# A change to a kernel

A Trainium2 kernel in raw Bass. Each change is traced through the code before it is run; then its result is given, and at the end why.

## The inputs

From the reference program:

~~~python
D_MODEL = 1024
BATCH = 1
SEQ = 256
DEPTH = 2
N_MIXERS = 2
MIX_WIDTH = 2 * D_MODEL
EPS = 1e-6
MEM_LEN = 256
MEM_HEADS = 4
MEM_WIDTH = MIX_WIDTH // 4
MEM_HEAD_DIM = MEM_WIDTH // MEM_HEADS
SSD_HEAD_DIM = 64
SSD_INNER = MIX_WIDTH - MEM_WIDTH
SSD_HEADS = SSD_INNER // SSD_HEAD_DIM
SSD_GROUPS = 4
SSD_HEADS_PER_GROUP = SSD_HEADS // SSD_GROUPS
SSD_STATE = 128
SSD_CONV = 4
SSD_CHUNK = 128
SSD_CONV_DIM = SSD_INNER + 2 * SSD_GROUPS * SSD_STATE
SSD_IN = SSD_INNER + SSD_CONV_DIM + SSD_HEADS + MEM_WIDTH
SB_HEAD_DIM = 128
SB_WIDTH = MIX_WIDTH - MEM_WIDTH
SB_HEADS = SB_WIDTH // SB_HEAD_DIM
SB_BLOCK = 128
SB_IN = 3 * SB_WIDTH + MEM_WIDTH
FFN_HIDDEN = ((-(-8 * D_MODEL // 3) + 255) // 256) * 256
N_SSD_LAYERS = (DEPTH + 1) // 2
N_SB_LAYERS = DEPTH // 2
kernel_name = "hybrid_ssd_stickbreak_memxattn_trunk"
~~~

The reference program's inputs, by name, type and shape:

~~~text
x: float32 [1, 256, 1024]
mem: float32 [1, 256, 1024]
mix_norm_g: float32 [2, 1024]
ffn_norm_g: float32 [2, 1024]
mem_norm_g: float32 [1024]
mem_w_kv: float32 [2, 1024, 1024]
mem_q_norm_g: float32 [2, 128]
mem_k_norm_g: float32 [2, 128]
ssd_w_in: float32 [1, 1024, 4632]
ssd_conv_w: float32 [1, 4, 2560]
ssd_conv_b: float32 [1, 2560]
ssd_dt_bias: float32 [1, 24]
ssd_a_log: float32 [1, 24]
ssd_d: float32 [1, 24]
ssd_norm_g: float32 [1, 1536]
ssd_w_out: float32 [1, 2048, 1024]
sb_w_in: float32 [1, 1024, 5120]
sb_q_norm_g: float32 [1, 128]
sb_k_norm_g: float32 [1, 128]
sb_w_out: float32 [1, 2048, 1024]
ffn_w_gate_up: float32 [2, 1024, 5632]
ffn_w_down: float32 [2, 2816, 1024]
~~~

## The kernel

This version passes the check below. Parts that the changes do not touch are left out, as marked.

~~~python
from contextlib import ExitStack
import concourse.bass as bass
from concourse import mybir
P = 128
SEQ, D, MEM = 256, 1024, 256
TOK = SEQ // P
KT = D // P
MIX = 2 * D
MEM_W = MIX // 4
MEM_HEADS = 4
INNER = MIX - MEM_W
GROUPS, STATE, HP = 4, 128, 64
HEADS = INNER // HP
HPG = HEADS // GROUPS
GW = INNER // GROUPS
CONV = 4
CONV_DIM = INNER + 2 * GROUPS * STATE
SB_HEADS = INNER // P
FFN = ((-(-8 * D // 3) + 255) // 256) * 256
EPS = 1e-6
FT = CONV_DIM // P
MT = MIX // P
HT = FFN // P
SCALE = float(P) ** -0.5
RING = 4
COLS = 512
UNIT_KT = 4
QM0 = INNER + CONV_DIM
DTQ = (HEADS + MEM_W) // 2
XB = INNER
IN0 = [("dtq0", QM0, DTQ), ("dtq1", QM0 + DTQ, DTQ),
       ("B", XB + INNER, COLS), ("C", XB + INNER + COLS, COLS),
       ("xs0", XB, COLS), ("xs1", XB + COLS, COLS), ("xs2", XB + 2 * COLS, COLS),
       ("km0", 0, COLS), ("vm0", MEM_W, COLS), ("km1", 0, COLS), ("vm1", MEM_W, COLS),
       ("z0", 0, COLS), ("z1", COLS, COLS), ("z2", 2 * COLS, COLS)]
IN1 = [("qm1", 3 * INNER, COLS)] + [(f"k{j}", INNER + j * COLS, COLS) for j in range(3)] + \
      [b for j in range(3) for b in ((f"q{j}", j * COLS, COLS), (f"v{j}", 2 * INNER + j * COLS, COLS))]
FFN_BLOCKS = FFN // 256
OUT0_ROWS = [12, 0, 14, 2, 4, 6, 8, 10]
OUT1_ROWS = [12, 14, 0, 2, 4, 6, 8, 10]
DOWN_ROWS = list(range(0, HT, 2))
# ... lines 42 to 49 left out
UNITS = U_DOWN1 + len(DOWN_ROWS)
U_SEG = 17
# ... lines 52 to 59 left out
GC = [(g, c) for g in range(GROUPS) for c in range(TOK)]
HEAD_NORMS = ["qm0", "km0", "km1", "qm1", "k0", "k1", "k2", "q0", "q1", "q2"]
PLAN = {u: [] for u in range(-1, UNITS)}
def _plan():
    def at(u, *steps):
        PLAN[u] += steps
    def block_end(name):
        names = [n for n, _, _ in IN0]
        if name in names:
            return U_IN0 + 2 * names.index(name) + 1
        return U_IN1 + 2 * [n for n, _, _ in IN1].index(name) + 1
    def input_transposes(u, p):
        at(u, *[("xT", p, t, h) for t in range(TOK) for h in range(2)])
    at(-1, ("par", 0))
    input_transposes(-1, 0)
    at(1, ("par", 1))
    at(2, ("dt",))
    at(5, ("cs",))
    at(6, ("memnorm",))
    at(8, ("csT",))
    at(5, ("hT", "qm0", 0), ("hT", "qm0", 1))
    for i, u in enumerate((6, 8, 10, 12, 14)):
        for h in range(2):
            at(u + h, ("xb", i, h))
            if i >= 3:
                continue
            at(u + h + 1, ("silu", i, h))
        if i == 0:
            at(7, ("memT", 0, 0), ("memT", 0, 1))
        elif i == 1:
# ... lines 90 to 108 left out
    def memory_attention(l, u_scores, u_p, u_o):
        for u, (hp, t) in zip(u_scores, [(0, 0), (0, 1), (1, 0), (1, 1)]):
            at(u, ("sc", l, hp, t))
            at(u + 1, ("pn", l, hp, t))
        for hp in range(2):
            at(u_p[2 * hp], ("pT", l, 2 * hp))
            at(u_p[2 * hp + 1], ("pT", l, 2 * hp + 1))
            at(u_o[hp], ("mo", l, hp))
        for steps in PLAN.values():
            if ("mo", l, 0) in steps and ("pT", l, 2) in steps:
                assert steps.index(("mo", l, 0)) < steps.index(("pT", l, 2))
# ... lines 120 to 148 left out
NO_BANK = ("gate", "silu", "seg", "segm", "pn", "dt", "memnorm", "sps", "zd", "hn")
EARLY, MIDDLE = ("seg", "pn", "zd", "sps", "hn"), ("segm",)
USES = {s: i for i, s in enumerate(s for u in sorted(PLAN) for s in PLAN[u] if s[0] not in NO_BANK)}
NAT = {"qm0": ("hT", "qm0", 1), "B": ("xb", 0, 1), "C": ("xb", 1, 1), "xs0": ("xb", 2, 1),
       "xs1": ("xb", 3, 1), "xs2": ("xb", 4, 1), "km0": ("hT", "km0", 1), "km1": ("hT", "km1", 1)}
NAT.update({n: ("hT", n, 1) for n in ("qm1", "k0", "k1", "k2", "q0", "q1", "q2")})
NAT_ORDER = list(NAT)
assert HEAD_NORMS == [n for n in NAT_ORDER if n[0] in "kq"]
CONV_TILES = [12, 16, 0, 4, 8]
def trunk(nc, x, mem, mix_norm_g, ffn_norm_g, mem_norm_g, mem_w_kv, mem_q_norm_g, mem_k_norm_g,
          ssd_w_in, ssd_conv_w, ssd_conv_b, ssd_dt_bias, ssd_a_log, ssd_d, ssd_norm_g, ssd_w_out,
          sb_w_in, sb_q_norm_g, sb_k_norm_g, sb_w_out, ffn_w_gate_up, ffn_w_down, out):
    F, R, I32 = mybir.dt.float32, mybir.dt.float32r, mybir.dt.int32
    ACT, ALU, AX = mybir.ActivationFunctionType, mybir.AluOpType, mybir.AxisListType
    ctx = ExitStack()
    with ctx:
        def sb(name, shape, dt=F):
            return ctx.enter_context(nc.sbuf_tensor(name, shape, dt))
        def under(specs):
            guards = [nc.sbuf_tensor(*s) for s in specs]
            made = [g.__enter__() for g in guards]
            for g in reversed(guards):
                g.__exit__(None, None, None)
            return made
        UW = UNIT_KT * COLS
        raw = under([(f"raw{i}", [P, UW], F) for i in range(RING)])
        lo = [sb(f"lo{i}", [P, UW], R) for i in range(RING)]
        hi = [sb(f"hi{i}", [P, UW], R) for i in range(RING)]
        aT_hi = sb("aT_hi", [P, KT, SEQ], R)
        aT_lo = sb("aT_lo", [P, KT, SEQ], R)
# ... lines 179 to 181 left out
        hg2 = sb("hg", [P, 2, 4, P])
        hg = [hg2[:, i] for i in range(2)]
# ... lines 184 to 187 left out
        ones = sb("ones", [P, P])
        tgt_r, ones_r = sb("tgt_r", [P, P], R), sb("ones_r", [P, P], R)
        ROWS_A, ROWS_B = 80 + 20 + 8, 16 + 12 + 6
        vrow = sb("vrow", [P, 3, P])
        vcol = sb("vcol", [P, ROWS_A + ROWS_B + 16])
# ... lines 193 to 196 left out
        def cols(n):
            taken[0] += n
            return small[:, taken[0] - n:taken[0]]
        bias_b, alog_b, d_b = cols(HEADS), cols(HEADS), cols(HEADS)
        dtv, dta, dt = cols(2 * HEADS), cols(2 * HEADS), cols(2 * HEADS)
        da, cs, ecs, dte = cols(2 * HEADS), cols(2 * HEADS), cols(HEADS), cols(HEADS)
# ... lines 203 to 225 left out
        mT_hi = sb("mT_hi", [P, KT, SEQ], R)
        mT_lo = sb("mT_lo", [P, KT, SEQ], R)
# ... lines 228 to 237 left out
        def qmT(l, h):
            return qmT0[:, h:h + 2, :] if l == 0 else hg[h // 2].rearrange("p (a b) t -> p a (b t)", a=2)
        acc = [[ctx.enter_context(nc.psum_tensor(f"acc{i}{j}", [P, COLS], F)) for j in range(2)]
               for i in range(2)]
        bank = [ctx.enter_context(nc.psum_tensor(f"bank{i}", [P, COLS], F)) for i in range(4)]
        cs_rows = nc.dram_tensor("cs_rows", (TOK * GROUPS, HPG * P), F, kind="Internal").ap()
        sems = {}
        def S(name):
            if name not in sems:
                sems[name] = ctx.enter_context(nc.semaphore(name))
            return sems[name]
        raw_landed = [S(f"raw_landed{i}") for i in range(RING)]
        hi_ready, lo_ready, unit_used = S("hi_ready"), S("lo_ready"), S("unit_used")
        acc_done = S("acc_done")
        acc_free = [S(f"acc_free{i}") for i in range(2)]
        bank_full = [S(f"bank_full{i}") for i in range(4)]
        bank_read = [S(f"bank_read{i}") for i in range(4)]
        def col_unit(w, c0, width, half):
            rows = w[half * UNIT_KT * P:(half + 1) * UNIT_KT * P, c0:c0 + width]
            return rows.rearrange("(t p) n -> p t n", p=P)
        def gate_up_unit(l, j, half):
            return [col_unit(ffn_w_gate_up[l], g * FFN + j * 256, 256, half) for g in range(2)]
        def row_unit(w, kt):
            return w[kt * P:(kt + 2) * P, :].rearrange("(t p) n -> p t n", p=P)
        SRC = []
        for name, c0, width in IN0:
# ... lines 264 to 272 left out
        LANDED = []
        for u, (src, _) in enumerate(SRC):
            LANDED.append((LANDED[u - RING] if u >= RING else 0) + 16 * (2 if isinstance(src, list) else 1))
        ENDS = {}
        for i, (name, _, width) in enumerate(IN0):
            ENDS[U_IN0 + 2 * i + 1] = ("block", A_IN0 + i, name, width)
        for i, (name, _, width) in enumerate(IN1):
# ... lines 280 to 286 left out
        for u in sorted(ENDS):
            kind, a = ENDS[u][:2]
            done_before[a] = total
            total += 3 if kind == "rows" else 1
        def wait_acc(eng, u, j, rows_j=None):
            kind, a = ENDS[u][:2]
            if j == (3 if kind == "rows" else 1):
                eng.wait_ge(unit_used, u + 1)
            else:
                eng.wait_ge(acc_done, done_before[a] + j + 1)
        ROWS_AT = [A_OUT0, A_DOWN0, A_OUT1, A_DOWN1]
        MODE = {}
# ... lines 299 to 307 left out
        def wait_acc_read(eng, a, j):
            eng.wait_ge(acc_free[a % 2], col_free[a] - TOK + j + 1)
        def T(step):
            return bank[USES[step] % 4]
        def wait_full(eng, step):
            eng.wait_ge(bank_full[USES[step] % 4], USES[step] // 4 + 1)
        def wait_read(eng, step):
            eng.wait_ge(bank_read[USES[step] % 4], USES[step] // 4 + 1)
        def filled(step, ins):
            ins.then_inc(bank_full[USES[step] % 4], 1)
        def read(step, ins):
            ins.then_inc(bank_read[USES[step] % 4], 1)
        BLOCK_ACC = {n: A_IN0 + i for i, (n, _, _) in enumerate(IN0)}
        BLOCK_ACC.update({n: A_IN1 + i for i, (n, _, _) in enumerate(IN1)})
        def natb(name):
            return nat[NAT_ORDER.index(name) % 2]
        def each(ap, n):
            return ap.unsqueeze(2).broadcast_to([P, ap.shape[1], n])
        def whole(ap, k):
            return ap.unsqueeze(1).broadcast_to([P, k, ap.shape[1]])
        def heads_of(c, g, n=HPG, first=0):
            at = c * HEADS + g * HPG + first
            return slice(at, at + n)
        def conv_w(j, ft):
            return vcol[:, j * FT + ft:j * FT + ft + 1]
        def conv_b(ft):
            return vcol[:, 80 + ft:81 + ft]
        MIX_G = ROWS_A + ROWS_B
        XT_GAIN = [MIX_G, ROWS_A, MIX_G + KT, ROWS_A + KT, 100]
        NORM_G = ROWS_A + 16
        MQ, MK, SQ_, SK_ = ROWS_A + 28, ROWS_A + 30, ROWS_A + 32, ROWS_A + 33
        def xt_index(step):
            if step[0] == "memT":
                return 4 + 2 * step[1] + step[2]
            _, p, t, h = step
            return (0 if p == 0 else 4 + 4 * p) + 2 * t + h
        def weights(h):
            c = slice(0, SEQ) if h % 2 == 0 else slice(SEQ, SEQ + P)
            return lsb[:, h // 2 % 2 * 2:h // 2 % 2 * 2 + 2, c]
        SC_ORDER = [(l, hp, t) for l in range(2) for hp in range(2) for t in range(TOK)]
        block = ctx.enter_context(nc.Block())
        @block.sync
        def _(sp):
            def x_in(t):
                for h in range(2):
                    c = slice(h * COLS, (h + 1) * COLS)
                    sp.dma_start(xr[:, t, c], x[0, t * P:(t + 1) * P, c]).then_inc(S(f"x_landed{t}{h}"), 16)
            def cs_out():
                wait_read(sp, ("csT",))
                sp.dma_start(cs_rows.rearrange("k (h t) -> (k h) t", h=HPG),
                             vrow[0:TOK * HEADS, 2, :]).then_inc(S("cs_rows_written"), 16)
            def decays_in(i):
                g, c = GC[i]
                sp.wait_ge(S("cs_rows_written"), 16)
                if i >= 3:
                    wait_full(sp, ("yd", *GC[i - 3]))
                k = c * GROUPS + g
                sp.dma_start(segs[i % 3].rearrange("p h t -> p (h t)"),
                             cs_rows[k:k + 1, :].broadcast_to([P, HPG * P])).then_inc(S(f"decays_landed{i % 3}"), 16)
            for u in range(UNITS):
                if u in (0, 2):
                    x_in(u // 2)
                if u == RING + 3:
                    for t in range(TOK):
                        sp.dma_start(memn[:, t, :], mem[0, t * P:(t + 1) * P, :]).then_inc(S("mem_landed"), 16)
                src, n = SRC[u]
                if u >= RING:
                    sp.wait_ge(unit_used, u - RING + 1)
                srcs = src if isinstance(src, list) else [src]
                dst = raw[u % RING][:, 0:n].rearrange("p (t g n) -> p t g n", t=srcs[0].shape[1], g=len(srcs))
                for g, part in enumerate(srcs):
                    sp.dma_start(dst[:, :, g, :], part).then_inc(raw_landed[u % RING], 16)
                if u == 8 + RING:
                    cs_out()
# ... lines 382 to 384 left out
        def _(pool):
            nc.gpsimd.memset(ones[:], 1.0).then_inc(S("ones_made"), 1)
            pool.wait_ge(S("ones_made"), 1)
            for m, op, cm, step in ((ident, ALU.is_equal, 1, -1), (tle, ALU.is_ge, -1, 1),
# ... lines 389 to 431 left out
            def diag_mask(v):
                return nc.gpsimd.tensor_tensor(v, v, whole(tlt[:], 2), ALU.mult)
# ... lines 434 to 452 left out
        def _(act):
            made = [0]
            def link(ins):
                made[0] += 1
                ins.then_inc(S("act_seq"), 1)
                act.wait_ge(S("act_seq"), made[0])
            def f(out_, in_, func=ACT.Copy, **k):
                return nc.scalar.activation(out_, in_, func, **k)
            act.dma_start(vrow[0:16, 2, :], mix_norm_g.rearrange("l (f p) -> (l f) p", p=P)).then_inc(S("gain_landed"), 16)
            act.preload_act_table_set("natural_log_exp_and_others")
            split_at = [0]
            def split_to(u):
                while split_at[0] < min(u, UNITS):
                    v = split_at[0]
                    n = SRC[v][1]
                    act.wait_ge(raw_landed[v % RING], LANDED[v])
                    f(hi[v % RING][:, 0:n], raw[v % RING][:, 0:n]).then_inc(hi_ready, 1)
                    split_at[0] += 1
            ssq_sums = [0]
            def sum_squares(p, src):
                i = ssq_sums[0]
                for t in range(TOK):
                    f(sq[:], src[:, t, :], ACT.Square, accum_out=ssq_x[:, t:t + 1]).then_inc(S("x_ssq"), 1)
                    act.wait_ge(S("x_ssq"), TOK * i + t + 1)
                ssq_sums[0] += 1
            def end_block(u, a, name, width):
                rs = rstd_x[4 if name[1:2] == "m" and name[0] in "kv" else (0 if u < U_OUT0 else 2)]
                if name == "dtq0":
                    act.wait_ge(S("rstd"), 1)
                if name == "km0":
                    act.wait_ge(S("rstd"), 2)
                if name == "qm1":
                    act.wait_ge(S("rstd"), 4)
                if name in NAT_ORDER and NAT_ORDER.index(name) >= 2:
                    wait_full(act, NAT[NAT_ORDER[NAT_ORDER.index(name) - 2]])
                for t in range(TOK):
                    wait_acc(act, u, t)
                    ps, r = acc[a % 2][t], rs[:, t:t + 1]
                    if name == "dtq0":
                        link(f(dtv[:, t * HEADS:(t + 1) * HEADS], ps[:, 0:HEADS], scale=r))
                        last = f(natb("qm0")[:, t, 0:width - HEADS], ps[:, HEADS:width], scale=r)
                    elif name == "dtq1":
                        last = f(natb("qm0")[:, t, DTQ - HEADS:MEM_W], ps[:, 0:width], scale=r)
                    elif name[0] == "z":
                        j = int(name[1])
                        last = f(zs[:, t, j * COLS:(j + 1) * COLS], ps[:], ACT.Silu if j else ACT.Copy, scale=r)
                    elif name[:2] == "vm":
                        last = f(vm[int(name[2])][:, t, :], ps[:], scale=r)
                    elif name[0] == "v":
                        j = int(name[1])
                        last = f(vn[:, t, j * COLS:(j + 1) * COLS], ps[:], scale=r)
                    else:
                        last = f(natb(name)[:, t, :], ps[:], scale=r)
                    last.then_inc(acc_free[a % 2], 1)
                name = "qm0" if name == "dtq1" else name
                if name in HEAD_NORMS:
                    i = HEAD_NORMS.index(name)
                    wait_acc_read(act, a, 1)
                    wait_acc_read(act, a - 1, 1)
                    if i:
                        act.wait_ge(S("nat_normed"), i)
                    f(sq[:], natb(name)[:].rearrange("p t n -> p (t n)"), ACT.Square).then_inc(S("squares"), 1)
            def dt_scan():
                act.wait_ge(S("dt_biased"), 1)
                link(f(dta, dtv, ACT.Abs))
                link(f(dta, dta, ACT.Exp, scale=-1.0))
                f(dta, dta, ACT.Ln, bias=1.0).then_inc(S("dt_log"), 1)
                act.wait_ge(S("head_vectors_landed"), 48)
                f(alog_b, alog_b, ACT.Exp).then_inc(S("dt_log"), 1)
            def step_xT(step):
                i = xt_index(step)
                mem_ = step[0] == "memT"
                t, h = step[-2:]
                dst = (mT_hi if mem_ else aT_hi)[:, 4 * h:4 * h + 4, t * P:(t + 1) * P]
                act.wait_ge(S("hg"), i + 1)
                f(dst, hg[i % 2]).then_inc(S("aT_hi"), 1)
            def conv_first(i, h):
                step, n = ("xb", i, h), 2 * i + h
                ft = CONV_TILES[i] + 2 * h
                wait_full(act, step)
                if n >= 2:
                    act.wait_ge(S("conv_silu"), n - 1)
                for q in range(2):
                    last = f(conv[n % 2][:, q, :], T(step)[:, q * SEQ:(q + 1) * SEQ], ACT.Identity,
                             scale=conv_w(3, ft + q), bias=conv_b(ft + q))
                last.then_inc(S("conv_first"), 1)
            def conv_silu(i, h):
                wait_read(act, ("xb", i, h))
                if i >= 3 and h == 0:
                    wait_full(act, ("xsn", i - 3, 1))
                dst = bcT[:, 4 * i + 2 * h:4 * i + 2 * h + 2, :] if i < 2 else xsT[:, 2 * h:2 * h + 2, :]
                f(dst, conv[h][:], ACT.Silu).then_inc(S("conv_silu"), 1)
            def steps(step):
                kind = step[0]
                if kind in ("xT", "memT"):
# ... lines 548 to 666 left out
                    wait_full(act, step)
                    f(oT_hi1[:, step[1], :], T(step)[:, 0:SEQ]).then_inc(S("O_hi"), 1)
            for u in range(-1, UNITS):
                if ("xT", 0, 0, 0) in PLAN[u] or u in ENDS and ENDS[u][0] == "rows":
                    if u == UNITS - 1:
                        break
                    for t in range(TOK):
                        if u >= 0:
                            split_to(u + 2 + t)
                        for step in PLAN[u]:
                            if step[0] == "xT" and step[2] == t:
                                steps(step)
                        if u < 0:
                            split_to(u + 3 + t)
                    split_to(u + 4)
                    if u == -1:
                        for t in range(TOK):
                            for h in range(2):
# ... lines 685 to 722 left out
        def _(dve):
            made = [0]
            def link(ins):
                made[0] += 1
                ins.then_inc(S("dve_seq"), 1)
                dve.wait_ge(S("dve_seq"), made[0])
            v = nc.vector
            split_at = [0]
            def split_to(u):
                while split_at[0] < min(u, UNITS):
                    w = split_at[0]
                    n = SRC[w][1]
                    dve.wait_ge(hi_ready, w + 1)
                    v.tensor_tensor(lo[w % RING][:, 0:n], raw[w % RING][:, 0:n],
                                    hi[w % RING][:, 0:n].bitcast(F), ALU.subtract).then_inc(lo_ready, 1)
                    split_at[0] += 1
            def rsqrt(dst, ssq, n, count, done, nth):
                a, h, t = v8[:, 0:n], h8[:, 0:n], t8[:, 0:n]
                link(v.tensor_scalar(a, ssq, 1.0 / count, EPS, ALU.mult, ALU.add))
                link(v.tensor_scalar(t.bitcast(I32), a.bitcast(I32), 1, None, ALU.logical_shift_right))
                link(v.tensor_scalar(h, a, -0.5, None, ALU.mult))
                link(v.tensor_scalar(dst.bitcast(I32), t.bitcast(I32), -1.0, float(0x5f3759df), ALU.mult, ALU.add))
                for i in range(3):
                    link(v.tensor_tensor(t, dst, dst, ALU.mult))
                    link(v.tensor_tensor(t, t, h, ALU.mult))
                    last = v.scalar_tensor_tensor(dst, t, 1.5, dst, ALU.add, ALU.mult)
                    if i < 2:
                        link(last)
                last.then_inc(done, 1)
                dve.wait_ge(done, nth)
            def row_norm(p, i):
                dve.wait_ge(S("x_ssq"), TOK * i)
                rsqrt(rstd_x[p], ssq_x, 2, D, S("rstd"), i)
            def input_tile(first):
                halves = [first[:-1] + (h,) for h in range(2)]
                mem_, t = first[0] == "memT", first[-2]
                for h, step in enumerate(halves):
                    g0 = XT_GAIN[4 if mem_ else step[1]] + 4 * h
                    wait_full(dve, step)
                    v.tensor_tensor(hg[h], T(step)[:].rearrange("p (k t) -> p k t", k=4),
                                    each(vcol[:, g0:g0 + 4], P), ALU.mult).then_inc(S("hg"), 1)
                for h, step in enumerate(halves):
                    sl = (slice(None), slice(4 * h, 4 * h + 4), slice(t * P, (t + 1) * P))
                    dve.wait_ge(S("aT_hi"), xt_index(step) + 1)
                    read(step, v.tensor_tensor((mT_lo if mem_ else aT_lo)[sl], hg[h],
                                               (mT_hi if mem_ else aT_hi)[sl].bitcast(F), ALU.subtract))
            def steps(step):
                kind = step[0]
                if kind == "par" and step[1] == 0:
# ... lines 772 to 784 left out
                elif kind == "dt":
                    dve.wait_ge(S("head_vectors_landed"), 48)
                    for t in range(TOK):
                        wait_acc_read(dve, BLOCK_ACC["dtq0"], t)
                    b2 = dtv.rearrange("p (t h) -> p t h", t=TOK)
                    v.tensor_tensor(b2, b2, whole(bias_b, TOK), ALU.add).then_inc(S("dt_biased"), 1)
# ... lines 791 to 930 left out
                elif kind == "sps":
                    dve.wait_ge(S("sp_hi"), step[1] // 2 + 1)
                    v.tensor_tensor(sp_parts[1][:], spb[:], sp_parts[0][:].bitcast(F),
                                    ALU.subtract).then_inc(S("sp_lo"), 1)
                elif kind == "O":
                    h = step[1]
# ... lines 937 to 939 left out
            def head_norm(name):
                i = HEAD_NORMS.index(name)
                dve.wait_ge(S("squares"), i + 1)
                link(v.reduce_sum(ssq8, sq[:].rearrange("p (h n) -> p h n", n=P), axis=AX.X))
                rsqrt(r8, ssq8, 8, P, S("head_rstd"), i + 1)
                b = natb(name)[:].rearrange("p t (h n) -> p (t h) n", n=P)
                v.tensor_tensor(b, b, each(r8, P), ALU.mult).then_inc(S("nat_normed"), 1)
            for u in range(-1, UNITS):
                rows = u in ENDS and ENDS[u][0] == "rows"
                if u == -1 or rows:
                    if u == -1:
                        steps(("par", 0))
                    i = ENDS[u][2] + 1 if rows else 0
                    if rows:
                        split_to(u + 2)
                    for t in range(TOK):
                        for h in range(2 if rows else 0):
                            wait_acc(dve, u, 2 * t + h)
                            xs_ = xr[:, t, h * COLS:(h + 1) * COLS]
                            v.tensor_tensor(xs_, acc[(ENDS[u][1] + t) % 2][h][:], xs_,
                                            ALU.add).then_inc(S("x_added"), 1)
                        if rows:
                            split_to(u + 2 + t)
                        if u < UNITS - 1:
                            input_tile(("xT", i, t, 0))
                        if not rows:
                            split_to(u + 3 + t)
                    if u < UNITS - 1:
                        split_to(u + 4)
                        row_norm(i, i + 2 if i else 1)
                    continue
                for step in PLAN[u]:
                    if step[0] in EARLY:
# ... lines 973 to 977 left out
                if u in ENDS:
                    kind, a = ENDS[u][:2]
                    name = ENDS[u][2]
                    if kind == "ffn":
# ... lines 982 to 985 left out
                        for t in range(TOK):
                            dve.wait_ge(S("gate_silu"), TOK * n + t + 1)
                            v.scalar_tensor_tensor(un[:, j % 2, t, :], acc[a % 2][t][:, 256:512],
                                                   rstd_x[2 * l + 1][:, t:t + 1], sg[:, j % 2, t, :],
                                                   ALU.mult, ALU.mult).then_inc(acc_free[a % 2], 1)
                for step in PLAN[u]:
                    if step[0] not in EARLY + MIDDLE:
                        steps(step)
        @block.tensor
        def _(pe):
            mm = nc.tensor.matmul
            def begin(step):
                i = USES[step]
                if i >= 4:
                    pe.wait_ge(bank_read[i % 4], i // 4)
                return bank[i % 4]
            def tr(dst, src):
                return nc.tensor.transpose(dst, src, ident[:])
            def products(ps, stat_hi, stat_lo, mov_hi, mov_lo, first, last):
                mm(ps, stat_hi, mov_lo, start=first, stop=False)
                mm(ps, stat_hi, mov_hi, start=False, stop=False)
                return mm(ps, stat_lo, mov_hi, start=False, stop=last)
            def wait_acc_free(a, j):
                b = a - 2
                if b < 0:
                    return
                if b in MODE:
                    _, i, t = MODE[b]
                    pe.wait_ge(S("x_added"), 4 * i + 2 * t + j + 1)
                else:
                    wait_acc_read(pe, b, j)
            def col_products(u, a, half, t, width, act_hi, act_lo):
                s = u % RING
                pe.wait_ge(lo_ready, u + 1)
                if half == 0:
                    wait_acc_free(a, t)
                for k in range(UNIT_KT):
                    kt = half * UNIT_KT + k
                    tt, w = slice(t * P, (t + 1) * P), slice(k * width, (k + 1) * width)
                    last = products(acc[a % 2][t][:, 0:width], act_hi[:, kt, tt], act_lo[:, kt, tt],
                                    hi[s][:, w], lo[s][:, w], kt == 0, kt == KT - 1)
                return last
            def row_products(u, a, kt0, t, first, final, act_hi, act_lo):
                s = u % RING
                pe.wait_ge(lo_ready, u + 1)
                for h in range(2):
                    if first:
                        wait_acc_free(a + t, h)
                    for k in range(2):
                        tt, w = slice(t * P, (t + 1) * P), slice(k * D + h * COLS, k * D + (h + 1) * COLS)
                        last = products(acc[(a + t) % 2][h][:], act_hi[:, kt0 + k, tt], act_lo[:, kt0 + k, tt],
                                        hi[s][:, w], lo[s][:, w], first and k == 0, final and k == 1)
                    if final and (t, h) != (1, 1):
                        last.then_inc(acc_done, 1)
                return last
            def steps(step):
                kind = step[0]
                if kind in NO_BANK:
# ... lines 1044 to 1191 left out
            def wait_acc_read_all(a):
                for t in range(TOK):
                    wait_acc_read(pe, a, t)
            def inputs_ready(p, t):
                for h in range(2):
                    wait_read(pe, ("memT", t, h) if p == 4 else ("xT", p, t, h))
            def column_phase(u0, a0, p, widths, memory=()):
                for i, width in enumerate(widths):
                    u, a = u0 + 2 * i, a0 + i
                    operand = (mT_hi, mT_lo) if i in memory else (aT_hi, aT_lo)
                    if i == 0:
                        inputs_ready(p, 0)
                        col_products(u, a, 0, 0, width, *operand)
                        for h in range(2):
                            steps(("xT", p, 1, h))
                        col_products(u + 1, a, 1, 0, width, *operand).then_inc(acc_done, 1)
                        inputs_ready(p, 1)
                        col_products(u, a, 0, 1, width, *operand).then_inc(unit_used, 1)
                        for step in PLAN[u]:
                            steps(step)
                        col_products(u + 1, a, 1, 1, width, *operand).then_inc(unit_used, 1)
                        for step in PLAN[u + 1]:
                            steps(step)
                        continue
                    if memory and i == min(memory):
                        for t in range(TOK):
                            inputs_ready(4, t)
                    for half in range(2):
                        last = col_products(u + half, a, half, 0, width, *operand)
                        if half == 1:
                            last.then_inc(acc_done, 1)
                        col_products(u + half, a, half, 1, width, *operand).then_inc(unit_used, 1)
                        for step in PLAN[u + half]:
                            steps(step)
            def row_phase(u0, a0, p, rows, needs, act_hi, act_lo):
                def part(i, t):
                    return row_products(u0 + i, a0, rows[i], t, i == 0, i == len(rows) - 1, act_hi, act_lo)
                n = len(rows)
                for i in range(n - 2):
                    for step in needs(rows[i]):
                        wait_read(pe, step)
                    part(i, 0)
                    part(i, 1).then_inc(unit_used, 1)
                    for step in PLAN[u0 + i]:
                        steps(step)
                for i in (n - 2, n - 1):
                    for step in needs(rows[i]):
                        wait_read(pe, step)
                    part(i, 0)
                part(n - 2, 1).then_inc(unit_used, 1)
                for h in range(2 if p else 0):
                    steps(("xT", p, 0, h))
                part(n - 1, 1).then_inc(unit_used, 1)
            def keep_warm(n):
                for _ in range(n):
                    mm(bank[3][:, 0:P], ones[:], ones[:], start=True, stop=True)
            pe.wait_ge(S("ones_made"), 1)
            keep_warm(7)
            for step in PLAN[-1]:
                if step[:1] + step[2:3] != ("xT", 1):
                    steps(step)
            keep_warm(10)
            column_phase(U_IN0, A_IN0, 0, [b[2] for b in IN0], [i for i, b in enumerate(IN0) if b[0][1:2] == "m"])
            row_phase(U_OUT0, A_OUT0, 1, OUT0_ROWS,
                      lambda kt: [("mo", 0, (kt - 12) // 2)] if kt >= 12 else [("yT", kt // 2)], oT_hi0, oT_lo0)
# ... lines 1257 to 1264 left out
_INS = ["x", "mem", "mix_norm_g", "ffn_norm_g", "mem_norm_g", "mem_w_kv", "mem_q_norm_g", "mem_k_norm_g",
        "ssd_w_in", "ssd_conv_w", "ssd_conv_b", "ssd_dt_bias", "ssd_a_log", "ssd_d", "ssd_norm_g", "ssd_w_out",
        "sb_w_in", "sb_q_norm_g", "sb_k_norm_g", "sb_w_out", "ffn_w_gate_up", "ffn_w_down"]
def kernel(**inputs):
# ... lines 1269 to 1273 left out
    for name in _INS:
        a = np.ascontiguousarray(inputs[name])
        arrays[f"in_{name}"] = a
        args.append(nc.dram_tensor(f"in_{name}", a.shape, mybir.dt.from_np(a.dtype), kind="ExternalInput").ap())
    out = nc.dram_tensor("out", (1, SEQ, D), mybir.dt.float32, kind="ExternalOutput").ap()
# ... lines 1279 to 1281 left out
~~~

## The check

Each version is built for the chip and then run in the instruction-level simulator with its race detector on. The run must end, and the outputs must be finite and agree with the reference within bounds. A version can fail by a data race, a semaphore race, a deadlock, NaN or inf, wrong values, a read of memory that it has not written, or a refusal by the build. The simulator fills memory that was never written with NaN and refuses most reads of bytes that still belong to an earlier tile.

## Change 1, to the kernel above

~~~diff
--- before.py
+++ after.py
@@ -28,8 +28,8 @@
 QM0 = INNER + CONV_DIM
 DTQ = (HEADS + MEM_W) // 2
 XB = INNER
-IN0 = [("dtq0", QM0, DTQ), ("dtq1", QM0 + DTQ, DTQ),
-       ("B", XB + INNER, COLS), ("C", XB + INNER + COLS, COLS),
+IN0 = [("B", XB + INNER, COLS), ("dtq0", QM0, DTQ), ("dtq1", QM0 + DTQ, DTQ),
+       ("C", XB + INNER + COLS, COLS),
        ("xs0", XB, COLS), ("xs1", XB + COLS, COLS), ("xs2", XB + 2 * COLS, COLS),
        ("km0", 0, COLS), ("vm0", MEM_W, COLS), ("km1", 0, COLS), ("vm1", MEM_W, COLS),
        ("z0", 0, COLS), ("z1", COLS, COLS), ("z2", 2 * COLS, COLS)]
@@ -73,17 +73,16 @@
     at(-1, ("par", 0))
     input_transposes(-1, 0)
     at(1, ("par", 1))
-    at(2, ("dt",))
-    at(5, ("cs",))
-    at(6, ("memnorm",))
+    at(4, ("dt",))
+    at(6, ("cs",))
+    at(7, ("hT", "qm0", 0), ("hT", "qm0", 1), ("memnorm",))
     at(8, ("csT",))
-    at(5, ("hT", "qm0", 0), ("hT", "qm0", 1))
-    for i, u in enumerate((6, 8, 10, 12, 14)):
+    for i, u in enumerate((2, 8, 10, 12, 14)):
         for h in range(2):
             at(u + h, ("xb", i, h))
             if i >= 3:
                 continue
-            at(u + h + 1, ("silu", i, h))
+            at((u if i else 6) + h + 1, ("silu", i, h))
         if i == 0:
             at(7, ("memT", 0, 0), ("memT", 0, 1))
         elif i == 1:
@@ -149,7 +148,7 @@
 NO_BANK = ("gate", "silu", "seg", "segm", "pn", "dt", "memnorm", "sps", "zd", "hn")
 EARLY, MIDDLE = ("seg", "pn", "zd", "sps", "hn"), ("segm",)
 USES = {s: i for i, s in enumerate(s for u in sorted(PLAN) for s in PLAN[u] if s[0] not in NO_BANK)}
-NAT = {"qm0": ("hT", "qm0", 1), "B": ("xb", 0, 1), "C": ("xb", 1, 1), "xs0": ("xb", 2, 1),
+NAT = {"B": ("xb", 0, 1), "qm0": ("hT", "qm0", 1), "C": ("xb", 1, 1), "xs0": ("xb", 2, 1),
        "xs1": ("xb", 3, 1), "xs2": ("xb", 4, 1), "km0": ("hT", "km0", 1), "km1": ("hT", "km1", 1)}
 NAT.update({n: ("hT", n, 1) for n in ("qm1", "k0", "k1", "k2", "q0", "q1", "q2")})
 NAT_ORDER = list(NAT)
@@ -273,6 +272,17 @@
         LANDED = []
         for u, (src, _) in enumerate(SRC):
             LANDED.append((LANDED[u - RING] if u >= RING else 0) + 16 * (2 if isinstance(src, list) else 1))
+        PIECES = [2 if u < 2 else 1 for u in range(UNITS)]
+        def split_count(u, piece):
+            return sum(PIECES[:u]) + piece + 1
+        def piece_cols(u, piece):
+            n = SRC[u][1] // PIECES[u]
+            return slice(piece * n, (piece + 1) * n)
+        def wait_landed(eng, u, piece):
+            if piece == 0:
+                eng.wait_ge(raw_landed[u % RING], LANDED[u])
+            else:
+                eng.wait_ge(S(f"raw_rest{u}"), 16)
         ENDS = {}
         for i, (name, _, width) in enumerate(IN0):
             ENDS[U_IN0 + 2 * i + 1] = ("block", A_IN0 + i, name, width)
@@ -364,9 +374,19 @@
                 k = c * GROUPS + g
                 sp.dma_start(segs[i % 3].rearrange("p h t -> p (h t)"),
                              cs_rows[k:k + 1, :].broadcast_to([P, HPG * P])).then_inc(S(f"decays_landed{i % 3}"), 16)
-            for u in range(UNITS):
-                if u in (0, 2):
-                    x_in(u // 2)
+            def piece_in(u, piece):
+                src, n = SRC[u]
+                dst = raw[u][:, 0:n].rearrange("p (t n) -> p t n", t=UNIT_KT)
+                kk = slice(piece * 2, piece * 2 + 2)
+                sem = S(f"raw_rest{u}") if piece else raw_landed[u]
+                sp.dma_start(dst[:, kk, :], src[:, kk, :]).then_inc(sem, 16)
+            x_in(0)
+            piece_in(0, 0)
+            x_in(1)
+            piece_in(0, 1)
+            piece_in(1, 0)
+            piece_in(1, 1)
+            for u in range(2, UNITS):
                 if u == RING + 3:
                     for t in range(TOK):
                         sp.dma_start(memn[:, t, :], mem[0, t * P:(t + 1) * P, :]).then_inc(S("mem_landed"), 16)
@@ -461,13 +481,24 @@
             act.dma_start(vrow[0:16, 2, :], mix_norm_g.rearrange("l (f p) -> (l f) p", p=P)).then_inc(S("gain_landed"), 16)
             act.preload_act_table_set("natural_log_exp_and_others")
             split_at = [0]
+            def split_piece(v, piece):
+                c = piece_cols(v, piece)
+                wait_landed(act, v, piece)
+                f(hi[v % RING][:, c], raw[v % RING][:, c]).then_inc(hi_ready, 1)
             def split_to(u):
                 while split_at[0] < min(u, UNITS):
-                    v = split_at[0]
-                    n = SRC[v][1]
-                    act.wait_ge(raw_landed[v % RING], LANDED[v])
-                    f(hi[v % RING][:, 0:n], raw[v % RING][:, 0:n]).then_inc(hi_ready, 1)
+                    for piece in range(PIECES[split_at[0]]):
+                        split_piece(split_at[0], piece)
                     split_at[0] += 1
+            def first_inputs():
+                split_piece(0, 0)
+                for h in range(2):
+                    step_xT(("xT", 0, 0, h))
+                split_piece(0, 1)
+                for h in range(2):
+                    step_xT(("xT", 0, 1, h))
+                split_at[0] = 1
+                split_to(3)
             ssq_sums = [0]
             def sum_squares(p, src):
                 i = ssq_sums[0]
@@ -477,7 +508,7 @@
                 ssq_sums[0] += 1
             def end_block(u, a, name, width):
                 rs = rstd_x[4 if name[1:2] == "m" and name[0] in "kv" else (0 if u < U_OUT0 else 2)]
-                if name == "dtq0":
+                if name == "B":
                     act.wait_ge(S("rstd"), 1)
                 if name == "km0":
                     act.wait_ge(S("rstd"), 2)
@@ -530,6 +561,8 @@
                 step, n = ("xb", i, h), 2 * i + h
                 ft = CONV_TILES[i] + 2 * h
                 wait_full(act, step)
+                if n == 0:
+                    wait_read(act, ("par", 1))
                 if n >= 2:
                     act.wait_ge(S("conv_silu"), n - 1)
                 for q in range(2):
@@ -667,18 +700,18 @@
                     wait_full(act, step)
                     f(oT_hi1[:, step[1], :], T(step)[:, 0:SEQ]).then_inc(S("O_hi"), 1)
             for u in range(-1, UNITS):
-                if ("xT", 0, 0, 0) in PLAN[u] or u in ENDS and ENDS[u][0] == "rows":
+                if u == -1 or u in ENDS and ENDS[u][0] == "rows":
                     if u == UNITS - 1:
                         break
-                    for t in range(TOK):
-                        if u >= 0:
+                    if u == -1:
+                        first_inputs()
+                    else:
+                        for t in range(TOK):
                             split_to(u + 2 + t)
-                        for step in PLAN[u]:
-                            if step[0] == "xT" and step[2] == t:
-                                steps(step)
-                        if u < 0:
-                            split_to(u + 3 + t)
-                    split_to(u + 4)
+                            for step in PLAN[u]:
+                                if step[0] == "xT" and step[2] == t:
+                                    steps(step)
+                        split_to(u + 4)
                     if u == -1:
                         for t in range(TOK):
                             for h in range(2):
@@ -728,13 +761,15 @@
                 dve.wait_ge(S("dve_seq"), made[0])
             v = nc.vector
             split_at = [0]
+            def split_piece(w, piece):
+                c = piece_cols(w, piece)
+                dve.wait_ge(hi_ready, split_count(w, piece))
+                v.tensor_tensor(lo[w % RING][:, c], raw[w % RING][:, c],
+                                hi[w % RING][:, c].bitcast(F), ALU.subtract).then_inc(lo_ready, 1)
             def split_to(u):
                 while split_at[0] < min(u, UNITS):
-                    w = split_at[0]
-                    n = SRC[w][1]
-                    dve.wait_ge(hi_ready, w + 1)
-                    v.tensor_tensor(lo[w % RING][:, 0:n], raw[w % RING][:, 0:n],
-                                    hi[w % RING][:, 0:n].bitcast(F), ALU.subtract).then_inc(lo_ready, 1)
+                    for piece in range(PIECES[split_at[0]]):
+                        split_piece(split_at[0], piece)
                     split_at[0] += 1
             def rsqrt(dst, ssq, n, count, done, nth):
                 a, h, t = v8[:, 0:n], h8[:, 0:n], t8[:, 0:n]
@@ -753,19 +788,39 @@
             def row_norm(p, i):
                 dve.wait_ge(S("x_ssq"), TOK * i)
                 rsqrt(rstd_x[p], ssq_x, 2, D, S("rstd"), i)
+            def input_gain(step):
+                h = step[-1]
+                g0 = XT_GAIN[4 if step[0] == "memT" else step[1]] + 4 * h
+                wait_full(dve, step)
+                v.tensor_tensor(hg[h], T(step)[:].rearrange("p (k t) -> p k t", k=4),
+                                each(vcol[:, g0:g0 + 4], P), ALU.mult).then_inc(S("hg"), 1)
+            def input_lo(step):
+                mem_, (t, h) = step[0] == "memT", step[-2:]
+                sl = (slice(None), slice(4 * h, 4 * h + 4), slice(t * P, (t + 1) * P))
+                dve.wait_ge(S("aT_hi"), xt_index(step) + 1)
+                read(step, v.tensor_tensor((mT_lo if mem_ else aT_lo)[sl], hg[h],
+                                           (mT_hi if mem_ else aT_hi)[sl].bitcast(F), ALU.subtract))
             def input_tile(first):
                 halves = [first[:-1] + (h,) for h in range(2)]
-                mem_, t = first[0] == "memT", first[-2]
-                for h, step in enumerate(halves):
-                    g0 = XT_GAIN[4 if mem_ else step[1]] + 4 * h
-                    wait_full(dve, step)
-                    v.tensor_tensor(hg[h], T(step)[:].rearrange("p (k t) -> p k t", k=4),
-                                    each(vcol[:, g0:g0 + 4], P), ALU.mult).then_inc(S("hg"), 1)
-                for h, step in enumerate(halves):
-                    sl = (slice(None), slice(4 * h, 4 * h + 4), slice(t * P, (t + 1) * P))
-                    dve.wait_ge(S("aT_hi"), xt_index(step) + 1)
-                    read(step, v.tensor_tensor((mT_lo if mem_ else aT_lo)[sl], hg[h],
-                                               (mT_hi if mem_ else aT_hi)[sl].bitcast(F), ALU.subtract))
+                for step in halves:
+                    input_gain(step)
+                for step in halves:
+                    input_lo(step)
+            def first_inputs():
+                input_gain(("xT", 0, 0, 0))
+                input_gain(("xT", 0, 0, 1))
+                split_piece(0, 0)
+                input_lo(("xT", 0, 0, 0))
+                wait_read(dve, ("xT", 0, 0, 0))
+                input_gain(("xT", 0, 1, 0))
+                split_piece(0, 1)
+                input_lo(("xT", 0, 1, 0))
+                input_lo(("xT", 0, 0, 1))
+                wait_read(dve, ("xT", 0, 0, 1))
+                input_gain(("xT", 0, 1, 1))
+                input_lo(("xT", 0, 1, 1))
+                split_at[0] = 1
+                split_to(3)
             def steps(step):
                 kind = step[0]
                 if kind == "par" and step[1] == 0:
@@ -945,28 +1000,26 @@
                 b = natb(name)[:].rearrange("p t (h n) -> p (t h) n", n=P)
                 v.tensor_tensor(b, b, each(r8, P), ALU.mult).then_inc(S("nat_normed"), 1)
             for u in range(-1, UNITS):
-                rows = u in ENDS and ENDS[u][0] == "rows"
-                if u == -1 or rows:
-                    if u == -1:
-                        steps(("par", 0))
-                    i = ENDS[u][2] + 1 if rows else 0
-                    if rows:
-                        split_to(u + 2)
+                if u == -1:
+                    steps(("par", 0))
+                    first_inputs()
+                    row_norm(0, 1)
+                    continue
+                if u in ENDS and ENDS[u][0] == "rows":
+                    i = ENDS[u][2] + 1
+                    split_to(u + 2)
                     for t in range(TOK):
-                        for h in range(2 if rows else 0):
+                        for h in range(2):
                             wait_acc(dve, u, 2 * t + h)
                             xs_ = xr[:, t, h * COLS:(h + 1) * COLS]
                             v.tensor_tensor(xs_, acc[(ENDS[u][1] + t) % 2][h][:], xs_,
                                             ALU.add).then_inc(S("x_added"), 1)
-                        if rows:
-                            split_to(u + 2 + t)
+                        split_to(u + 2 + t)
                         if u < UNITS - 1:
                             input_tile(("xT", i, t, 0))
-                        if not rows:
-                            split_to(u + 3 + t)
                     if u < UNITS - 1:
                         split_to(u + 4)
-                        row_norm(i, i + 2 if i else 1)
+                        row_norm(i, i + 2)
                     continue
                 for step in PLAN[u]:
                     if step[0] in EARLY:
@@ -1016,10 +1069,12 @@
                     wait_acc_read(pe, b, j)
             def col_products(u, a, half, t, width, act_hi, act_lo):
                 s = u % RING
-                pe.wait_ge(lo_ready, u + 1)
                 if half == 0:
                     wait_acc_free(a, t)
+                per = UNIT_KT // PIECES[u]
                 for k in range(UNIT_KT):
+                    if k % per == 0:
+                        pe.wait_ge(lo_ready, split_count(u, k // per))
                     kt = half * UNIT_KT + k
                     tt, w = slice(t * P, (t + 1) * P), slice(k * width, (k + 1) * width)
                     last = products(acc[a % 2][t][:, 0:width], act_hi[:, kt, tt], act_lo[:, kt, tt],
@@ -1027,7 +1082,7 @@
                 return last
             def row_products(u, a, kt0, t, first, final, act_hi, act_lo):
                 s = u % RING
-                pe.wait_ge(lo_ready, u + 1)
+                pe.wait_ge(lo_ready, split_count(u, 0))
                 for h in range(2):
                     if first:
                         wait_acc_free(a + t, h)
@@ -1199,6 +1254,17 @@
                 for i, width in enumerate(widths):
                     u, a = u0 + 2 * i, a0 + i
                     operand = (mT_hi, mT_lo) if i in memory else (aT_hi, aT_lo)
+                    if p == i == 0:
+                        for half in range(2):
+                            for t in range(TOK):
+                                wait_read(pe, ("xT", 0, t, half))
+                                last = col_products(u + half, a, half, t, width, *operand)
+                                if half == 1 and t == 0:
+                                    last.then_inc(acc_done, 1)
+                            last.then_inc(unit_used, 1)
+                            for step in PLAN[u + half]:
+                                steps(step)
+                        continue
                     if i == 0:
                         inputs_ready(p, 0)
                         col_products(u, a, 0, 0, width, *operand)
@@ -1244,13 +1310,14 @@
                 part(n - 1, 1).then_inc(unit_used, 1)
             def keep_warm(n):
                 for _ in range(n):
-                    mm(bank[3][:, 0:P], ones[:], ones[:], start=True, stop=True)
+                    mm(acc[1][0][:, 0:P], ones[:], ones[:], start=True, stop=True)
             pe.wait_ge(S("ones_made"), 1)
             keep_warm(7)
             for step in PLAN[-1]:
-                if step[:1] + step[2:3] != ("xT", 1):
-                    steps(step)
-            keep_warm(10)
+                steps(step)
+                if step == ("xT", 0, 0, 1):
+                    keep_warm(4)
+            keep_warm(2)
             column_phase(U_IN0, A_IN0, 0, [b[2] for b in IN0], [i for i, b in enumerate(IN0) if b[0][1:2] == "m"])
             row_phase(U_OUT0, A_OUT0, 1, OUT0_ROWS,
                       lambda kt: [("mo", 0, (kt - 12) // 2)] if kt >= 12 else [("yT", kt // 2)], oT_hi0, oT_lo0)
~~~

### Trace

1. Hunks in order.
 - `IN0`: B becomes units 0-1 (a=0), dtq0 units 2-3 (a=1), dtq1 units 4-5 (a=2); C stays at 6-7.
 - `_plan`: dt to 4, cs to 6, hT qm0 and memnorm to 7, xb(0,h) to 2 and 3; silu(0,h) stays at 7 and 8. Bank numbers in `USES` shift.
 - `NAT`: B takes nat[0], qm0 takes nat[1].
 - `PIECES`: units 0 and 1 are split in two; `split_count` renumbers hi_ready and lo_ready; new semaphores raw_rest0 and raw_rest1.
 - Sync: `piece_in`, and x_in(1) moves earlier.
 - ACT: pieces, `first_inputs`, the rstd wait moves to B, `conv_first` gains a par 1 wait.
 - DVE: pieces, and a new order over hg and aT.
 - PE: lo_ready waits per piece, a new first block, all xT transposes up front, keep_warm moved to acc[1][0].

2. Piece DMAs. B has width 512, so n = 4*512 = 2048 and `dst` is [P,4,512]. Piece 0 covers kt 0-1, columns 0-1023; piece 1 covers 1024-2047, equal to `piece_cols`. Piece 0 raises raw_landed[u] to 16 = `LANDED[u]`; piece 1 raises raw_rest{u} to 16. Unit 4 then raises raw_landed[0] to 32 = LANDED[4], after `unit_used` reaches 1. No semaphore serves two piece DMAs in flight. The loop resumes at u=2, and x_in(1) was issued earlier, so no load is lost.

3. Do raw and lo share bytes? `under` frees raw before lo is made, so overlap is likely. The subtract reads and writes the same piece columns, after hi_ready says ACT has read that piece. Piece 1's DMA lands in other columns. If the shared range is raw[i] with lo[i], the in-place form is unaffected by the split.

4. Counts. split_count(0,0)=1, (0,1)=2, (1,0)=3, (1,1)=4, unit 2 gives 5, and unit u≥2 gives u+3. ACT alone raises hi_ready and DVE alone lo_ready, one per piece in that order. PE waits at k=0 and k=2 for units 0-1 (`per` = 2), at k=0 otherwise; `row_products` waits for split_count(u,0) = u+3. The last unit gets UNITS+2, matching the sum of `PIECES`.

5. Can `first_inputs` deadlock?
 - DVE: gain 00 (hg=1), gain 01 (hg=2), then split (0,0) needs hi_ready 1, which is ACT's first act.
 - ACT then does step_xT 00 and 01 with hg≥1 and hg≥2, making aT_hi 2.
 - DVE input_lo 00 needs aT_hi≥1, then gain 10 makes hg=3. ACT's piece (0,1) needs only raw_rest0; its step 10 needs hg≥3.
 - DVE split (0,1) needs hi_ready 2, input_lo 10 needs aT_hi≥3, input_lo 01 needs 2, gain 11 makes hg=4, and ACT makes aT_hi=4.
 Every wait points to an earlier act, so no cycle appears.

6. Is hg overwritten too early? hg[0] is rewritten by gain 10 after aT_hi≥1 (ACT has read it) and after `wait_read(dve, ("xT", 0, 0, 0))` (DVE's own subtract is complete). hg[1] likewise waits on xT 001. xt_index 2 and 3 pick hg[0] and hg[1] on ACT, as DVE does by h.

7. Banks: par 0 uses bank 0, xT00 bank 1, xT01 bank 2, xT10 bank 3, xT11 bank 0 again. xT11 waits bank_read[0]≥1, raised by the par 0 step, which DVE runs before everything else. The old keep_warm target, bank 3, would now meet xT10's data. The new target acc[1][0] is first used by dtq0 (a=1) with start=True on the same PE queue, and nothing reads it before. The Trainium skill states that matmuls complete in program order, so the later start overwrites the warm values.

8. First block on PE. Half 0 uses kt 0-3, exactly the h=0 transpose; half 1 uses h=1. `wait_read(pe, ("xT", 0, t, half))` covers the lo write and, through DVE's aT_hi wait, the hi write. By the block's end all four are seen, so later blocks need no further wait. unit_used rises once per unit, acc_done once after half 1, t=0; `wait_acc` for u=1 expects acc_done 1 and unit_used 2. These agree.

9. Does B evacuate with rstd ready? `if name == "B"` waits rstd 1; DVE does row_norm(0,1) before u=0. ACT's sum of squares follows `first_inputs` without needing B. dtq0 and dtq1 remain adjacent accumulators, so `wait_acc_read(act, a - 1, 1)` still names dtq0.

10. nat reuse. C (index 2, nat[0]) at unit 7 waits for ("xb",0,1) full, issued at unit 3. xs0 (nat[1]) at unit 9 waits for hT qm0 1, issued at unit 7. Both producers precede. The HEAD_NORMS assertion sees qm0, km0, km1 and so on unchanged.

11. Are conv weights present at unit 2? vcol columns 0-107 are presumably filled by par 1 at unit 1. The added `if n == 0: wait_read(act, ("par", 1))` orders ACT. DVE's convolution taps are left out; a wait on conv_first there would inherit the order. PE par 1 is idx 5, bank 1, awaiting xT00's read, which is done.

12. Does conv storage survive? conv[0] and conv[1] are filled at units 2 and 3 and consumed by silu at 7 and 8. `conv_first` for xb(1,0) at 8 waits conv_silu≥1, and for xb(1,1) at 9 waits ≥2. Both silus sit earlier on ACT, or in the unit before.

13. sq reuse: qm0's Square at unit 5 is read by head_norm; memnorm writes sq again at unit 7. PLAN[7] begins hT qm0 0, hT qm0 1, memnorm, so the hT steps still precede it as before, and those transposes depend on the normed nat. The hT branches are left out. DVE has the same list order, so no reversed waiting is printed.

14. Middle banks, counting from printed plan lines: par 1 is 5, xb(0,0) 6, xb(0,1) 7, cs 8, hT 9 and 10, memT 11 and 12. memT idx 11 waits for xb(0,1)'s read in bank 3, idx 12 for cs in bank 0. Each use begins after its predecessor's read, so increments by different engines stay ordered. dt at 4 follows dtq0's end at 3, and cs at 6 follows dt.

15. Weighing: no fault is found on the printed lines. The riskiest new access is the early use of vcol at unit 2, closed on ACT by the par 1 wait; next is hg[0]'s reuse, closed by `wait_read(dve, ("xT", 0, 0, 0))`. Remaining doubt lies in left-out step bodies that the moved plan entries use. A pass is the forecast.

Verdict before the run: it passes the check (chance of passing: 82 in 100).

### Result

The version passed the check. It also gave the right result on a Trainium2 chip.

## Why change 1 passed

A near version failed with a data race:

~~~text
RaceCondition: Single-core race (core 0)
READ(vcol) without proper synchronization with prior op WRITE(vcol) which is DVE instruction #30, but this READ is only synchronized with DVE instructions through #27.
Prior Instruction I-1616 : DVE TensorCopy wait:S[bank_full1]>=2 out=[dt.float32@vcol_set:[[158, 128], [1, 108]]] in=[dt.float32@bank1_set:[[512, 128], [1, 108]]]  update:S[dve_seq]++1
Current Instruction I-569 : ACT Activation wait:S[bank_full2]>=2 out=[dt.float32@zs_set+1024:[[3072, 128], [1, 256]]] in=[dt.float32@bank2_set:[[512, 128], [1, 256]], dt.float32@vcol_set+92:[[158, 128], [1, 1]], dt.float32@vcol_set+72:[[158, 128], [1, 1]], 0] func=ActivationFunctionType.Identity 
~~~

From that version to this one:

~~~diff
--- before.py
+++ after.py
@@ -562,4 +562,6 @@
                 ft = CONV_TILES[i] + 2 * h
                 wait_full(act, step)
+                if n == 0:
+                    wait_read(act, ("par", 1))
                 if n >= 2:
                     act.wait_ge(S("conv_silu"), n - 1)
~~~

The easiest place to break is the early convolution of B. The change moves `("xb", 0, 0)` from unit 6 to unit 2, one unit after `("par", 1)`, where DVE fills `vcol`. In `conv_first`, `wait_full(act, step)` covers only the PSUM bank: `("xb", 0, 0)` is use 6, so it waits for bank_full2 at 2. Scale and bias come from `vcol` columns 60+12 = 72 and 80+12 = 92, and that wait says nothing of them.

The near version's message names this pair: I-1616, the TensorCopy from bank 1 into 108 columns of `vcol`, and I-569, the Activation reading `vcol_set+72` and `vcol_set+92`. ACT was ordered with DVE only through #27, while the write is #30.

The added `wait_read(act, ("par", 1))` closes it. `("par", 1)` is use 5, so ACT waits for bank_read[1] at 2; use 1, `("xT", 0, 0, 0)`, gives the first increment. ACT is in order, so the later activations inherit the wait.

In the kernel before the change, the likely protector was `act.wait_ge(S("dt_biased"), 1)`: `dt` stood at unit 2, before the convolution at 6. It now stands at 4, behind it.

The rule comes from the message: a read needs synchronization with the write of the same bytes on another engine.

The trace in hindsight. The forecast was right. Step 11 decided it: it asked whether the conv weights are present at unit 2, put `("par", 1)` at use 5 in bank 1, and named the added wait; the message confirms the bank and the 108 columns. Step 11 presumed the `vcol` fill and did not see the DVE taps; step 13 rested on left-out `hT` and memnorm bodies; step 14 numbered banks across left-out plan lines. The pass settles these doubts for the simulated run, and the chip run gave the right result. It does not show the left-out lines themselves.

To carry over. When a consumer is moved earlier in a schedule, check every operand, the per-partition scale and bias included, for a wait that reaches its writer on another engine; a wait on the PSUM bank need not reach that writer, and an order once inherited from an intervening step may now come after the read.
